# Re-timing of the interleaved recurrent work in the tick table of the first layer's projections

A Trainium2 kernel in Tile, reviewed for correctness before it was run.

## The reference

~~~python
import jax
import jax.numpy as jnp
from jax import lax
import numpy as np
D_MODEL = 2048
BATCH = 1
SEQ = 256
DEPTH = 2
LRU_WIDTH = D_MODEL // 2
LRU_HEADS = 4
LRU_BLOCK = LRU_WIDTH // LRU_HEADS
CONV_WIDTH = 4
LRU_C = 8.0
HGRN_WIDTH = D_MODEL // 2
HGRN_EXPAND = 128
HGRN_HEADS = HGRN_WIDTH // HGRN_EXPAND
HGRN_HEAD_V = HGRN_WIDTH // HGRN_HEADS
HGRN_CHUNK = 64
ATTN_HEADS = 16
HEAD_DIM = D_MODEL // ATTN_HEADS
ROPE_DIM = HEAD_DIM // 4
ROPE_THETA = 500000.0
DILATED_GROUPS = ((128, 1), (512, 4), (2048, 16))
DSWA_BLOCK = 128
D_FF = 4 * D_MODEL
NORM_EPS = 1e-6
N_EVEN = (DEPTH + 1) // 2
N_ODD = DEPTH // 2
IN_SPLITS = (LRU_WIDTH, 2 * LRU_WIDTH, 2 * LRU_WIDTH + HGRN_WIDTH,
             2 * LRU_WIDTH + 2 * HGRN_WIDTH, 2 * LRU_WIDTH + 3 * HGRN_WIDTH)
IN_COLS = 2 * LRU_WIDTH + 4 * HGRN_WIDTH
kernel_name = 'hybrid_rglru_hgrn2_dilated_swa'
F32 = jnp.float32
def rms_norm(x, gain):
    xf = x.astype(F32)
    y = xf * lax.rsqrt(jnp.mean(xf * xf, axis=-1, keepdims=True) + NORM_EPS)
    return (y * gain.astype(F32)).astype(x.dtype)
def causal_depthwise_conv(x, w, b):
    out = lax.conv_general_dilated(
        x, w[:, None, :].astype(x.dtype), window_strides=(1,),
        padding=[(CONV_WIDTH - 1, 0)], dimension_numbers=('NWC', 'WIO', 'NWC'),
        feature_group_count=x.shape[-1])
    return out + b.astype(x.dtype)
def rg_lru(xb, w_a, b_a, w_i, b_i, lam):
    bsz, seq, _ = xb.shape
    xf = xb.astype(F32)
    xh = xf.reshape(bsz, seq, LRU_HEADS, LRU_BLOCK)
    r = jax.nn.sigmoid(jnp.einsum('bshi,hij->bshj', xh, w_a.astype(F32)).reshape(bsz, seq, LRU_WIDTH)
                       + b_a.astype(F32))
    i = jax.nn.sigmoid(jnp.einsum('bshi,hij->bshj', xh, w_i.astype(F32)).reshape(bsz, seq, LRU_WIDTH)
                       + b_i.astype(F32))
    log_a = -LRU_C * r * jax.nn.softplus(-lam.astype(F32))
    a = jnp.exp(log_a)
    u = jnp.sqrt(-jnp.expm1(2.0 * log_a)) * (i * xf)
    def combine(left, right):
        a_l, h_l = left
        a_r, h_r = right
        return a_l * a_r, a_r * h_l + h_r
    _, h = lax.associative_scan(combine, (a, u), axis=1)
    return h
def hgrn2(q_raw, f_raw, v_raw, g_raw, lower_bound, g_norm):
    bsz, seq, _ = q_raw.shape
    n_chunks = seq // HGRN_CHUNK
    q = jax.nn.silu(q_raw.astype(F32))
    fz = f_raw.astype(F32)
    log_f = jnp.log(lower_bound + (1.0 - lower_bound) * jax.nn.sigmoid(fz))
    k = (1.0 - lower_bound) * jax.nn.sigmoid(-fz)
    def to_chunks(t, d):
        return t.reshape(bsz, n_chunks, HGRN_CHUNK, HGRN_HEADS, d).transpose(1, 0, 3, 2, 4)
    xs = (to_chunks(q, HGRN_EXPAND), to_chunks(k, HGRN_EXPAND),
          to_chunks(log_f, HGRN_EXPAND), to_chunks(v_raw.astype(F32), HGRN_HEAD_V))
    causal = jnp.tril(jnp.ones((HGRN_CHUNK, HGRN_CHUNK), dtype=bool))[None, None, :, :, None]
    def chunk_step(state, inp):
        qc, kc, gc, vc = inp
        b = jnp.cumsum(gc, axis=2)
        b_last = b[:, :, -1:, :]
        o_inter = jnp.einsum('bhtk,bhkv->bhtv', qc * jnp.exp(b), state)
        decay = jnp.exp(jnp.where(causal, b[:, :, :, None, :] - b[:, :, None, :, :], -jnp.inf))
        scores = jnp.einsum('bhtk,bhsk,bhtsk->bhts', qc, kc, decay)
        o_intra = jnp.einsum('bhts,bhsv->bhtv', scores, vc)
        new_state = (jnp.exp(b_last[:, :, 0, :])[..., None] * state
                     + jnp.einsum('bhsk,bhsv->bhkv', kc * jnp.exp(b_last - b), vc))
        return new_state, o_inter + o_intra
    state0 = jnp.zeros((bsz, HGRN_HEADS, HGRN_EXPAND, HGRN_HEAD_V), F32)
    _, o = lax.scan(chunk_step, state0, xs)
    o = o.transpose(1, 0, 3, 2, 4).reshape(bsz, seq, HGRN_HEADS, HGRN_HEAD_V)
    o = o * lax.rsqrt(jnp.mean(o * o, axis=-1, keepdims=True) + NORM_EPS)
    o = o.reshape(bsz, seq, HGRN_WIDTH) * g_norm.astype(F32)
    return o * jax.nn.silu(g_raw.astype(F32))
def recurrent_mixers(h, w_in, conv_w, conv_b, w_a, b_a, w_i, b_i, lam, lower_bound, g_norm, w_out):
    proj = h @ w_in
    x_lru, y_lru, q_h, f_h, v_h, g_h = jnp.split(proj, list(IN_SPLITS), axis=-1)
    lru = rg_lru(causal_depthwise_conv(x_lru, conv_w, conv_b), w_a, b_a, w_i, b_i, lam)
    lru = lru * jax.nn.gelu(y_lru.astype(F32), approximate=True)
    hg = hgrn2(q_h, f_h, v_h, g_h, lower_bound, g_norm)
    mixed = jnp.concatenate([lru, hg], axis=-1).astype(h.dtype)
    return mixed @ w_out
def partial_rope(t, positions):
    half = ROPE_DIM // 2
    inv_freq = 1.0 / (ROPE_THETA ** (jnp.arange(half, dtype=F32) * (2.0 / ROPE_DIM)))
    ang = positions.astype(F32)[:, :, None, None] * inv_freq
    cos, sin = jnp.cos(ang), jnp.sin(ang)
    t1 = t[..., :half]
    t2 = t[..., half:ROPE_DIM]
    return jnp.concatenate([t1 * cos - t2 * sin, t2 * cos + t1 * sin, t[..., ROPE_DIM:]], axis=-1)
def dilated_branch(q, k, v, window, dilation):
    bsz, seq, nh, hd = q.shape
    n_dist = window // dilation
    qb = DSWA_BLOCK
    length = seq // dilation
    nb = -(-length // qb)
    lp = nb * qb
    groups = bsz * dilation
    def to_sub(t):
        t = t.reshape(bsz, length, dilation, nh, hd).transpose(0, 2, 3, 1, 4).reshape(groups, nh, length, hd)
        t = jnp.pad(t, ((0, 0), (0, 0), (0, lp - length), (0, 0)))
        return t.reshape(groups, nh, nb, qb, hd)
    def band(t):
        prev = jnp.pad(t, ((0, 0), (0, 0), (1, 0), (0, 0), (0, 0)))[:, :, :-1]
        return jnp.concatenate([prev, t], axis=3)
    def from_sub(t):
        t = t.reshape(groups, nh, lp, -1)[:, :, :length]
        return t.reshape(bsz, dilation, nh, length, -1).transpose(0, 3, 1, 2, 4).reshape(bsz, seq, nh, -1)
    qs = to_sub(q)
    kb = band(to_sub(k))
    vb = band(to_sub(v))
    s = jnp.einsum('ghnqd,ghnkd->ghnqk', qs, kb)
    qi = jnp.arange(qb)[:, None]
    kj = jnp.arange(2 * qb)[None, :]
    dist = qi - kj + qb
    key_idx = jnp.arange(nb)[:, None, None] * qb - qb + kj[None]
    mask = (dist >= 0) & (dist <= n_dist) & (key_idx >= 0)
    s = jnp.where(mask, s, -jnp.inf)
    m = jnp.max(s, axis=-1)
    p = jnp.exp(s - m[..., None])
    l = jnp.sum(p, axis=-1)
    o = jnp.einsum('ghnqk,ghnkd->ghnqd', p, vb)
    return from_sub(m), from_sub(l), from_sub(o)
def dilated_attention(h, positions, w_qkv, w_o):
    bsz, seq, _ = h.shape
    qkv = (h @ w_qkv).astype(F32).reshape(bsz, seq, 3, ATTN_HEADS, HEAD_DIM)
    q = partial_rope(qkv[:, :, 0], positions) * (HEAD_DIM ** -0.5)
    k = partial_rope(qkv[:, :, 1], positions)
    v = qkv[:, :, 2]
    branches = [dilated_branch(q, k, v, w, d) for (w, d) in DILATED_GROUPS]
    m_max = branches[0][0]
    for br in branches[1:]:
        m_max = jnp.maximum(m_max, br[0])
    w0 = jnp.exp(branches[0][0] - m_max)
    num = w0 * branches[0][2]
    den = w0 * branches[0][1]
    for m_b, l_b, o_b in branches[1:]:
        w_b = jnp.exp(m_b - m_max)
        num = num + w_b * o_b
        den = den + w_b * l_b
    out = (num / den).reshape(bsz, seq, D_MODEL).astype(h.dtype)
    return out @ w_o
def squared_relu_mlp(h, w1, w2):
    return jnp.square(jax.nn.relu(h @ w1)) @ w2
def setup_inputs(seed: int = 0) -> dict:
    key = jax.random.key(seed)
    ks = jax.random.split(key, 20)
    def nrm(k, shape, scale):
        return jax.random.normal(k, shape, F32) * scale
    x = nrm(ks[0], (BATCH, SEQ, D_MODEL), 1.0)
    positions = jnp.broadcast_to(jnp.arange(SEQ, dtype=jnp.int32), (BATCH, SEQ))
    norm_mix = 1.0 + nrm(ks[1], (DEPTH, D_MODEL), 0.05)
    norm_mlp = 1.0 + nrm(ks[2], (DEPTH, D_MODEL), 0.05)
    final_norm = 1.0 + nrm(ks[3], (D_MODEL,), 0.05)
    rec_w_in = nrm(ks[4], (N_EVEN, D_MODEL, IN_COLS), D_MODEL ** -0.5)
    rec_conv_w = nrm(ks[5], (N_EVEN, CONV_WIDTH, LRU_WIDTH), CONV_WIDTH ** -0.5)
    rec_conv_b = nrm(ks[6], (N_EVEN, LRU_WIDTH), 0.01)
    lru_w_a = nrm(ks[7], (N_EVEN, LRU_HEADS, LRU_BLOCK, LRU_BLOCK), LRU_BLOCK ** -0.5)
    lru_b_a = nrm(ks[8], (N_EVEN, LRU_WIDTH), 0.01)
    lru_w_i = nrm(ks[9], (N_EVEN, LRU_HEADS, LRU_BLOCK, LRU_BLOCK), LRU_BLOCK ** -0.5)
    lru_b_i = nrm(ks[10], (N_EVEN, LRU_WIDTH), 0.01)
    a_pow_c = jax.random.uniform(ks[11], (N_EVEN, LRU_WIDTH), F32, minval=0.9, maxval=0.999)
    a_base = a_pow_c ** (1.0 / LRU_C)
    lru_lambda = jnp.log(a_base) - jnp.log1p(-a_base)
    hgrn_lb_logits = nrm(ks[12], (DEPTH + 1, HGRN_WIDTH), 0.5)
    hgrn_g_norm = 1.0 + nrm(ks[13], (N_EVEN, HGRN_WIDTH), 0.05)
    rec_w_out = nrm(ks[14], (N_EVEN, D_MODEL, D_MODEL), D_MODEL ** -0.5)
    attn_w_qkv = nrm(ks[15], (N_ODD, D_MODEL, 3 * D_MODEL), D_MODEL ** -0.5)
    attn_w_o = nrm(ks[16], (N_ODD, D_MODEL, D_MODEL), D_MODEL ** -0.5)
    mlp_w1 = nrm(ks[17], (DEPTH, D_MODEL, D_FF), D_MODEL ** -0.5)
    mlp_w2 = nrm(ks[18], (DEPTH, D_FF, D_MODEL), D_FF ** -0.5)
    return {'x': x, 'positions': positions, 'norm_mix': norm_mix, 'norm_mlp': norm_mlp,
            'final_norm': final_norm, 'rec_w_in': rec_w_in, 'rec_conv_w': rec_conv_w,
            'rec_conv_b': rec_conv_b, 'lru_w_a': lru_w_a, 'lru_b_a': lru_b_a,
            'lru_w_i': lru_w_i, 'lru_b_i': lru_b_i, 'lru_lambda': lru_lambda,
            'hgrn_lb_logits': hgrn_lb_logits, 'hgrn_g_norm': hgrn_g_norm,
            'rec_w_out': rec_w_out, 'attn_w_qkv': attn_w_qkv, 'attn_w_o': attn_w_o,
            'mlp_w1': mlp_w1, 'mlp_w2': mlp_w2}
def reference(x, positions, norm_mix, norm_mlp, final_norm, rec_w_in, rec_conv_w, rec_conv_b,
              lru_w_a, lru_b_a, lru_w_i, lru_b_i, lru_lambda, hgrn_lb_logits, hgrn_g_norm,
              rec_w_out, attn_w_qkv, attn_w_o, mlp_w1, mlp_w2):
    lower_bounds = jnp.cumsum(jax.nn.softmax(hgrn_lb_logits.astype(F32), axis=0), axis=0)
    h = x
    for layer in range(DEPTH):
        hn = rms_norm(h, norm_mix[layer])
        j = layer // 2
        if layer % 2 == 0:
            mix = recurrent_mixers(hn, rec_w_in[j], rec_conv_w[j], rec_conv_b[j], lru_w_a[j],
                                   lru_b_a[j], lru_w_i[j], lru_b_i[j], lru_lambda[j],
                                   lower_bounds[layer], hgrn_g_norm[j], rec_w_out[j])
        else:
            mix = dilated_attention(hn, positions, attn_w_qkv[j], attn_w_o[j])
        h = h + mix
        h = h + squared_relu_mlp(rms_norm(h, norm_mlp[layer]), mlp_w1[layer], mlp_w2[layer])
    return rms_norm(h, final_norm)
_drawn_inputs = setup_inputs
def setup_inputs(seed=0):
    import zlib
    import numpy as np
    out = dict(_drawn_inputs(seed))
    spreads = {}
    factors = {'rec_conv_b': 3.025, 'lru_b_a': 64.0, 'lru_b_i': 58.083, 'hgrn_lb_logits': 3.279}
    for name, (base, spread) in spreads.items():
        noise = np.random.default_rng([zlib.crc32(name.encode()), seed]).standard_normal(out[name].shape)
        drawn = base * np.exp(spread * noise) if base else spread * noise
        out[name] = jnp.asarray(drawn.astype(out[name].dtype))
    for name, factor in factors.items():
        out[name] = (out[name] * factor).astype(out[name].dtype)
    return out
~~~

## The kernel before

This version passed the check below.

Parts that the change does not touch are left out, as marked.

~~~python
import math
from contextlib import ExitStack
import numpy as np
import concourse.bass as bass
import concourse.tile as tile
from concourse import mybir
from concourse._compat import with_exitstack
F32 = mybir.dt.float32
F32R = mybir.dt.float32r
BF16 = mybir.dt.bfloat16
I32 = mybir.dt.int32
I8 = mybir.dt.int8
AF = mybir.ActivationFunctionType
OP = mybir.AluOpType
AX = mybir.AxisListType
PSUM = bass.MemoryType.PSUM
P = 128
S = 256
D = 2048
KB = D // P
EPS = 1e-6
LEVELS = (1, 2, 4, 8, 16)
NLEV = len(LEVELS)
COLS = {}
# ... lines 25 to 30 left out
NCOL = _at
TC_ID, TC_LNC, TC_FREQ = 0, 128, 512
NTAB = 528
@with_exitstack
def trunk_kernel(ctx, tc, head, x, xtok, cols, tab, masks, pos, fin, w_in, w_gate, w_out, w_qkv, w_o, w1, w2, out):
    nc = tc.nc
    pool = lambda name, bufs=1, **kw: ctx.enter_context(tc.tile_pool(name=name, bufs=bufs, **kw))
# ... lines 38 to 48 left out
    V, A, T = nc.vector, nc.scalar, nc.tensor
    xall = act.tile([P, KB * S], F32, name="xall")
    xres = xall.rearrange("p (j d) -> p j d", j=2)
    bufa = act.tile([P, KB, 2 * S], F32R, name="bufa")
    class Chunks:
        def __init__(self):
            self.tiles = [act.tile([P, 4, 2 * S], F32R, name=f"bufb{n}") for n in range(4)]
# ... lines 56 to 65 left out
    opening = openers.enter_context(tc.tile_pool(name="opening", bufs=1))
    both_in = opening.tile([P, 8, S + 512], F32, name="both_in")
    x_in = opening.tile([P, 8, S], F32, name="x_in")
# ... lines 69 to 95 left out
    class Weights:
        def __init__(self, raw, step=2048):
            self.raw = raw
            self.hi = whi.tile([P, 2048], F32R, name="hi")
            self.lo = wlo.tile([P, 2048], F32R, name="lo")
# ... lines 101 to 113 left out
    def fetch():
# ... lines 115 to 119 left out
        with stream():
# ... lines 121 to 123 left out
            r = wraw.tile([P, 2048], F32, name="raw")
# ... lines 125 to 127 left out
    def combine(u, src, i, what, i0):
        def load(name, j, home=wraw):
            held[name] = home.tile([P, 2048], F32, name="raw" if home is wraw else name)
# ... lines 131 to 133 left out
        if what == "a":
            load("t1", i0 + 4, both)
            load("a", i)
            held["s"] = both.tile([P, 2048], F32, name="s")
# ... lines 138 to 158 left out
    def fetch_first():
        for u in range(4):
# ... lines 161 to 170 left out
            r = wraw.tile([P, 2048], F32, name="raw")
# ... lines 172 to 205 left out
    def after(ins, names):
        ins = getattr(ins, "ins", ins)
        for n in names:
            tc.add_manual_dep(ins, n, NOSYNC, reason="order on one engine")
# ... lines 210 to 212 left out
    spare = cst.tile([P, 1], F32, name="spare")
# ... lines 214 to 233 left out
    c_ = cst.tile([P, NCOL + 34], F32, name="c_")[:, :NCOL]
    col = lambda n, i=0, w=1: c_[:, COLS[n][0] + i:COLS[n][0] + i + w]
    ones = tmp.tile([P, ONES], F32, name="nr", bufs=1)[:, :P]
    V.memset(ones, 1.0)
    lut(spare, ones[:, :1], AF.Exp)
    warm = psc.tile([P, P], F32, name="po", bufs=1)
# ... lines 240 to 245 left out
    tab_ = cst.tile([P, NTAB], F32, name="tab_")
    msk = cst.tile([P, NLEV, P], I8, name="msk")
    ident = tab_[:, TC_ID:TC_ID + P]
    lnc = tab_[:, TC_LNC:TC_LNC + 384]
    epsc = cst.tile([P, 1], F32, name="epsc")
    V.memset(epsc, EPS)
    class Norm:
        def __init__(self, next=True):
            self.next = next
            self.ss = tmp.tile([P, 2, 4], F32, name="ss", bufs=2)
        def add(self, j, n, at=0, m=512, to=None):
            q = tmp.tile([P, S], F32, name="z").bitcast(BF16)
            A.activation(q[:, :m], xres[:, j, n * 512 + at:n * 512 + at + m], AF.Square,
                         accum_out=self.ss[:, j, n:n + 1] if to is None else to)
        def mean(self):
            m = tmp.tile([P, 2], F32, name="nm2", bufs=2)
# ... lines 262 to 268 left out
    def rstd(nrm):
        r = tmp.tile([P, 2], F32, name="nr2", bufs=2)
        rsqrt(r, nrm.mean(), 2)
        return r
    def rsqrt(r, v, n):
        t = tmp.tile([P, n], F32, name=f"rs{n}", bufs=2)
# ... lines 275 to 280 left out
    def tokens(src, i0, mov, kgs=(0, 1, 2, 3), by_k=False, behind=(), then=()):
        ks = PAIRED if src is w_o else range(KB)
        ps = [pmm.tile([P, 512], F32, name="p") for _ in range(2)]
# ... lines 284 to 312 left out
    def tokens_group(step, rt=None, by_k=False, behind=()):
        ticks[:] = TICKS.get(step, "").split()
        ps = tokens(w_in, 4 * PLACE[step], bufa, by_k=by_k)
        v = vgs.tile([P, 2, 512], F32, name="tk", bufs=7)
# ... lines 317 to 321 left out
    vgs = mixers.enter_context(tc.tile_pool(name="vgs", bufs=1))
    wk = mixers.enter_context(tc.tile_pool(name="wk", bufs=2))
    fetch()
    halfs = [after(nc.sync.dma_start(xres[:, 0], xtok[:, 0]), loads)]
    m = tmp.tile([P, 2], F32, name="nm2", bufs=2)
    squares = act.tile([P, 8, S], F32, name="bufb3")
# ... lines 328 to 337 left out
    rt = tmp.tile([P, 2], F32, name="nr2", bufs=2)
# ... lines 339 to 341 left out
    sp = cst.tile([P, 8], F32, name="sp")
    lam = col("lam", 0, 8)
    e1 = cst.tile([P, 8], F32, name="e1")
    e2 = cst.tile([P, 8], F32, name="e2")
    e3 = cst.tile([P, 8], F32, name="e3")
# ... lines 347 to 359 left out
    sp8 = cst.tile([P, 8], F32, name="sp8")
    V.tensor_scalar(sp8, sp, -8.0, None, op0=OP.mult)
    sp4 = cst.tile([P, 8], F32, name="sp4")
    V.tensor_scalar(sp4, sp, -4.0, None, op0=OP.mult)
    lb = cst.tile([P, 8], F32, name="lb")
    omlb = cst.tile([P, 8], F32, name="omlb")
    ex = cst.tile([P, 24], F32, name="ex")
# ... lines 367 to 378 left out
    def rotary():
        room = wk.tile([P, 128], F32, name="room", bufs=1)
# ... lines 381 to 383 left out
        cosT, sinT = (cst.tile([P, 2, 32], F32, name=name) for name in ("cosT", "sinT"))
# ... lines 385 to 388 left out
        MAGIC = 12582912.0
# ... lines 390 to 397 left out
        PI = float(np.nextafter(np.float32(math.pi), np.float32(0)))
# ... lines 399 to 411 left out
    def turned(name, tiles, at):
        p = psc.tile([P, 2, S], F32, name=name, bufs=1)
# ... lines 414 to 419 left out
    def hgrn(c2):
# ... lines 421 to 439 left out
        pd = psc.tile([P, 2, 2, P], F32, name=bank, bufs=1)
# ... lines 441 to 444 left out
        st = wk.tile([P, 2, 3, P], F32, name="st", bufs=2)
# ... lines 446 to 450 left out
        while c <= 128:
            yield
            pl = psc.tile([P, 2, 2, 64], F32, name="pl", bufs=2)
# ... lines 454 to 496 left out
        po = psc.tile([P, 2, 2, P], F32, name=bank, bufs=1)
# ... lines 498 to 502 left out
        if not at:
            roots[g] = wk.tile([P, 8], F32, name="hs", bufs=2)
        o = wk.tile([P, 2, 2, P], F32, name="ho", bufs=4)
# ... lines 506 to 512 left out
    def finish(g, half):
        if not half:
            hs = roots[g]
            V.tensor_scalar(hs, hs, 1.0 / P, EPS, op0=OP.mult, op1=OP.add)
            roots[g] = wk.tile([P, 8], F32, name="hr", bufs=2)
            rsqrt(roots[g], hs, 8)
        pair_ = [2 * half, 2 * half + 1]
        for at in pair_:
            o, z = outs[4 * g + at], done[f"g{g}"][:, :, at * P:at * P + P]
            s = wk.tile([P, 2, P], F32, name="g", bufs=2)
# ... lines 523 to 529 left out
        if g and not half:
            bufb.tiles[3] = act.tile([P, 4, 2 * S], F32R, name="bufb3")
# ... lines 532 to 534 left out
    xc = wk.tile([P, 8, S], F32, name="xc", bufs=1)
# ... lines 536 to 547 left out
    def lru_gates(gp):
        w = unit(w_gate, gp)
        room = rooms[gp] = act.tile([P, 8, S], F32, name="bufb3")
        for m in range(4):
            b = 4 * gp + m
            p = psc.tile([P, 512], F32, name="pl", bufs=2) if m % 2 else pmm.tile([P, 512], F32, name="p")
# ... lines 554 to 577 left out
    def lru_gelu(n):
        y = done[f"y{n}"]
        q = outs[f"y{n}"] = vgs.tile([P, 2, 512], F32, name="tk", bufs=7)
# ... lines 581 to 610 left out
    def open_pairs(layer):
        pool_ = pairs.enter_context(tc.tile_pool(name=f"pair{layer}", bufs=1))
        return pool_, pool_.tile([P, 4, 2, 512], F32R, name="formh")
    def close_mixers():
        nonlocal both, formx, pair, formh
        mixers.close()
        both = ctx.enter_context(tc.tile_pool(name="both", bufs=1))
        formx = both.tile([P, 4, 2, 512], F32R, name="formx")
# ... lines 619 to 639 left out
    def to_features(n, gname, forms=None):
        def work(half):
            k = 4 * n + 2 * half
            with urgent():
                p = psc.tile([P, 2, S], F32, name="pl", bufs=2)
# ... lines 645 to 651 left out
                z = pair.tile([P, 2, 2, P], F32, name="y4" if half else "y21")
# ... lines 653 to 659 left out
    def mixed_forms(m):
        z = pair.tile([P, 2, 2, P], F32, name="y1", bufs=2)
# ... lines 662 to 677 left out
    def blocks(src, i0, n0, mov, forms, events, final):
# ... lines 679 to 683 left out
        alpha, delta, gamma = (pmm.tile([P, 512], F32, name="p") for _ in range(3))
        beta = psc.tile([P, 512], F32, name=("pd" if i0 % 16 else "pt") if src is w_qkv else "po" if n0 else "pd", bufs=1)
# ... lines 686 to 698 left out
        for what, u in order_of(src, i0 + 4 * n0):
# ... lines 700 to 702 left out
            if what == "t4" and plains[0] == 2:
                times(beta, w, side[what], 0, S, beta[:, :S])
                final(0, 1, beta)
                rest = psc.tile([P, 512], F32, name="pt", bufs=1)
                times(rest, w, side[what], S, S, rest[:, :S])
                events["rest"](rest[:, :S])
            elif what != "n":
# ... lines 710 to 712 left out
                if what == "t1" and waiting:
                    with stream():
                        w = waiting.pop()
                        w.split(0, 2048)
                        tc.add_manual_dep(w.ins, read[-1], NOSYNC, reason="order on one engine")
# ... lines 718 to 728 left out
    def to_h(n, tiles):
        def work():
            ps = []
            for y in tiles:
                ps.append(psc.tile([P, 4, P], F32, name="pl", bufs=2))
# ... lines 734 to 750 left out
    def first(i0, n0):
        keep, tiles = {}, {}
        def hold(name, copy, bufs=1):
            def event(bank):
                with urgent():
                    keep[name] = pair.tile([P, 512], F32, name=name, bufs=bufs)
# ... lines 757 to 772 left out
        def final(n, j, bank):
            with urgent():
                if (n, j) == (1, 1):
                    keep["delta"] = bank
                elif (n, j) == (0, 1):
                    y = pair.tile([P, 512], F32, name="y21")
# ... lines 779 to 785 left out
    def second(i0, n0, nrm, r2, r2n, done, gains, src=w2):
# ... lines 787 to 801 left out
        if ending and n0:
            nrm.rest = tmp.tile([P, 2], F32, name="r2n", bufs=2)[:, :1]
# ... lines 804 to 816 left out
    def mlp(layer, nrm, nxt, gname):
        fing = []
        def gains():
            for n, name in enumerate(("y1", "y1", "y2", "y4")):
                fing.append(pair.tile([P, 512], F32, name=name, bufs=2 if n < 2 else 1))
# ... lines 822 to 824 left out
        r2n = tmp.tile([P, 2], F32, name="r2n", bufs=2)
# ... lines 826 to 834 left out
                    to_features(n, gname, formx if n < 2 else None)
                elif n != LAST:
                    def gain(n=n, at=slice(n * 512, n * 512 + 512)):
                        for j in range(2):
                            V.tensor_tensor(xres[:, j, at], xres[:, j, at], fing[n], OP.mult)
                    if n < 2:
                        turns.append([-3, gain])
                    else:
                        with urgent():
                            gain()
            for n in (0, 2):
                first(layer * 64 + q * 16, n)
            for n in (0, 2):
                second(layer * 64 + q * 16, n, ends, r2, r2n, done, gains if ends and not gname and not n else None)
        return fing
    nrm = out_project(w_out, "nmlp0", (2, 3, 0, 1))
    nx1 = Norm()
    mlp(0, nrm, nx1, "nmix1")
    pairs.close()
    vgs = mixers.enter_context(tc.tile_pool(name="vgs1", bufs=1))
    wk = mixers.enter_context(tc.tile_pool(name="wk2", bufs=2))
    def rope(t):
        t = t.rearrange("p j (h d) -> p j h d", d=P)
        a = tmp.tile([P, S], F32, name="z").rearrange("p (j h d) -> p j h d", j=2, h=4)
        cos, sin = (angles[name][:, :, None, :] for name in ("cos", "sin"))
        for half in range(2):
            at, other = (slice(16 * h, 16 * h + 16) for h in (half, 1 - half))
            V.tensor_tensor(a[..., at], t[..., other], sin[..., at].to_broadcast([P, 2, 4, 16]), OP.mult)
        t = t[..., :32]
        V.tensor_tensor(t, t, cos.to_broadcast([P, 2, 4, 32]), OP.mult)
        V.tensor_tensor(t, t, a, OP.add)
    def columns(i0, name, bufs, turned=False):
        v = vgs.tile([P, 2, 2, 512], F32, name=name, bufs=bufs)
        early = i0 == 0
        def hold(n, j, vector=False, scale=not early):
            def event(bank):
                with urgent():
                    if not vector:
                        if scale:
                            A.activation(v[:, j, n], bank, AF.Copy, scale=rt[:, j:j + 1])
                        else:
                            A.copy(v[:, j, n], bank)
                        return
                    i = (V.tensor_scalar(v[:, j, n], bank, rt[:, j:j + 1], None, op0=OP.mult) if scale else
                         V.tensor_copy(v[:, j, n], bank))
                    read[:] = [after(i, [])]
            return event
        def add(n, j, bank, op, scale=True):
            with urgent():
                if early:
                    args = (v[:, j, n], bank) if op == OP.subtract and n and j else (bank, v[:, j, n])
                    i = V.tensor_tensor(v[:, j, n], *args, op)
                    if scale:
                        A.activation(v[:, j, n], v[:, j, n], AF.Copy, scale=rt[:, j:j + 1])
                else:
                    r, op = (rtn, OP.add) if op == OP.subtract and n and j else (rt, op)
                    i = V.scalar_tensor_tensor(v[:, j, n], bank, r[:, j:j + 1], v[:, j, n], op0=OP.mult, op1=op)
                lastv[:] = [after(i, [])]
        def final(n, j, bank):
            if (n, j) == (0, 1):
                hold(0, 1, False, True)(bank)
            elif (n, j) == (1, 0):
                add(n, j, bank, OP.subtract)
            else:
                add(n, j, bank, OP.add, not n)
        def u3(bank):
            add(1, 1, bank, OP.subtract)
        blocks(w_qkv, i0, 0, bufa, formx, {"a": hold(0, 0), "t1": hold(1, 1, True), "t2": hold(1, 0), "t3": u3}, final)
        if turned:
            with urgent():
                for n in range(2):
                    rope(v[:, :, n])
            return v
        return v.rearrange("p j n c -> p j (n c)")
    def attend(hd, z):
        qk = room[:, hd % 3]
        q, k = qk[:, :S], qk[:, S:]
        at = slice((hd % 4) * P, (hd % 4) * P + P)
        def turned():
            with urgent():
                p = psc.tile([P, 512], F32, name="pl", bufs=2)
                for n in range(2):
                    for j in range(2):
                        turn(p[:, n * S + j * P:n * S + j * P + P], z[:, j, n, at])
                A.copy(qk, p)
        def scores():
            with urgent():
                ps_ = psc.tile([P, 384], F32, name="pl", bufs=2)
                mm(ps_[:, :P], q[:, :P], k[:, :P], start=True, stop=True)
                mm(ps_[:, P:], q[:, P:], k, start=True, stop=True)
                s = wk.tile([P, 384], F32, name="as", bufs=2)
                V.scalar_tensor_tensor(s, ps_, P ** -0.5, lnc, op0=OP.mult, op1=OP.add)
                nm = wk.tile([P, 2], F32, name="nm", bufs=2)
                ll = wk.tile([P, 2], F32, name="ll", bufs=2)
                both_ = (slice(0, P), slice(P, 384))
                for j, sl in enumerate(both_):
                    V.tensor_reduce(nm[:, j:j + 1], s[:, sl], AX.X, OP.max, negate=True)
                    lut(s[:, sl], s[:, sl], AF.Exp, bias=nm[:, j:j + 1], accum_out=ll[:, j:j + 1])
                V.reciprocal(ll, ll)
                for j, sl in enumerate(both_):
                    V.tensor_scalar(s[:, sl], s[:, sl], ll[:, j:j + 1], None, op0=OP.mult)
            made_s[hd] = s
        def weights():
            s = made_s.pop(hd)
            with urgent():
                pt = psc.tile([P, 384], F32, name="pl", bufs=2)
                for j in range(3):
                    turn(pt[:, j * P:j * P + P], s[:, j * P:j * P + P])
                if hd < 8:
                    st = room[:, 3]
                else:
                    if hd % 4 == 0:
                        held_t[hd // 4] = vgs.tile([P, 4, 512], F32, name="qk", bufs=2)
                    st = held_t[hd // 4][:, hd % 4]
                made_t[hd] = st[:, :384]
                A.copy(made_t[hd], pt)
        def mixed(name="po", bufs=1):
            vg, st = vgroups[hd // 8], made_t.pop(hd)
            if hd == 12:
                bufb.tiles[3] = act.tile([P, 4, 2 * S], F32R, name="bufb3")
            vs = slice((hd % 8) * P, (hd % 8) * P + P)
            with urgent():
                po = psc.tile([P, S], F32, name=name, bufs=bufs)
                mm(po, vg[:, 0, vs], st[:, :S], start=True, stop=False, skip_group_check=True)
                mm(po[:, P:], vg[:, 1, vs], st[:, S:], start=False, stop=True, skip_group_check=True)
                split_to(bufb[:, hd], po)
        return turned, scores, weights, mixed
    made_s, made_t, held_t = {}, {}, {}
    room = act.tile([P, 4, 512], F32, name="bufb3")
    with urgent():
        rt = rstd(nx1)
        rtn = tmp.tile([P, 2], F32, name="r2n", bufs=2)
        V.tensor_scalar(rtn, rt, -1.0, None, op0=OP.mult)
    lastv = []
    vgroups = [columns(0, "vg", 1)]
    mixes = []
    for g in range(4):
        z = columns(8 + 8 * g, "qk", 2, True)
        todo = [steps.pop(0) if steps else [] for _ in range(14)]
        for i in range(4):
            turned, scores, weights, mixed = attend(4 * g + i, z)
            for at_, f in zip(PLACES[i], (turned, scores, weights, mixed)):
                if f is mixed and g > 1:
                    mixes.append(f)
                else:
                    todo[at_].append(f)
        steps[:] = todo
    vgroups.append(columns(40, "vg", 1))
    def handover():
        nonlocal pair, formh
        mixers.close()
        pair, formh = open_pairs(1)
    banks = (("po", 1), ("pd", 1), ("pt", 1), ("pl", 2))
    mixes = [lambda f=f, bank=bank: f(*bank) for f, bank in zip(mixes, banks * 2)]
    steps[:] = [sum(steps, []) + mixes[:4], mixes[4:] + [handover]]
    nrm = out_project(w_o, "nmlp1", (0, 1, 2, 3))
    fnorm = Norm(False)
    fing = mlp(1, nrm, fnorm, None)
    done = [n for n in range(4) if n != LAST]
    rr = []
    with urgent():
        for j in range(2):
            m = tmp.tile([P, 1], F32, name="fm", bufs=2)
            r = tmp.tile([P, 1], F32, name="fr", bufs=2)
            t = tmp.tile([P, 1], F32, name="ft", bufs=2)
            ss = fnorm.ss[:, j]
            V.tensor_tensor(m, ss[:, done[0]:done[0] + 1], ss[:, done[1]:done[1] + 1], OP.add)
            V.tensor_tensor(m, m, ss[:, done[2]:done[2] + 1], OP.add)
            V.tensor_scalar(m, m, 1.0 / D, EPS, op0=OP.mult, op1=OP.add)
            V.scalar_tensor_tensor(m, ss[:, LAST:LAST + 1], 1.0 / D, m, op0=OP.mult, op1=OP.add)
            if j:
                V.scalar_tensor_tensor(m, fnorm.rest, 1.0 / D, m, op0=OP.mult, op1=OP.add)
            A.activation(t, m, AF.Sqrt)
            V.reciprocal(r, t)
            V.tensor_tensor(t, r, r, OP.mult)
            V.scalar_tensor_tensor(t, t, -0.5, m, op0=OP.mult, op1=OP.mult)
            V.scalar_tensor_tensor(r, t, 1.5, r, op0=OP.add, op1=OP.mult)
            rr.append(r)
        for j in range(2):
            for n, e in ((0, A), (1, V), (3, A), (LAST, V)):
                at = slice(n * 512, n * 512 + 512)
                x_ = xres[:, j, at]
                if n == LAST:
                    V.scalar_tensor_tensor(x_, x_, rr[j], fing[n], op0=OP.mult, op1=OP.mult)
                elif e is A:
                    A.activation(x_, x_, AF.Copy, scale=rr[j])
                else:
                    V.tensor_scalar(x_, x_, rr[j], None, op0=OP.mult)
            for h in range(2):
                at = slice(h * 1024, h * 1024 + 1024)
                (nc.scalar if j and h else nc.sync).dma_start(out[:, j, at], xres[:, j, at])
    pairs.close()
LAST = 2
LATE_SUM = 56
PRIO = 150
URGENT = 400
ORDER = "v0 x0 x1 G0 q0 f0 q1 f1 G1 v1 g0 y0 g1 y1"
TICKS = {
    "x1": "c c c . c c c .",
    "q0": ". e . e . e . e",
    "f0": "c c c . c ac bc .",
    "q1": "a b a b a b a b",
    "f1": "a b a b a b a b",
    "v1": "a be a be a be a be",
    "g0": "a b a b a b a b",
    "y0": "a b a b a b ad b",
    "g1": "a bd a bd a b d .",
    "y1": "d c d d c d c c",
    "o0": ". . . c c . . .",
}
PLACE = {step: n for n, step in enumerate(step for step in ORDER.split() if step[0] != "G")}
WARM = 9
ONES = 240
PLACES = ((2, 3, 5, 6), (2, 5, 8, 9), (3, 7, 10, 11), (4, 9, 12, 13))
LINE = 64
SCRATCH = 4096
_A = (("a", 0), ("t1", 4))
_B = (("t2", 5), ("c", None))
_C = (("t3", None), ("d", 1), ("n", 2), ("t4", None), ("n", 3))
ORDERS = (_A + (("n", 6),) + _B + (("n", 7),) + _C, _A + (("n", 7),) + _B + (("n", 6),) + _C,
          _A + (("n", 7),) + _B + (("n", 6), ("t3", None), ("d", 1), ("n", 2), ("n", 3), ("t4", None)))
NOSYNC = mybir.DependencyInfo(mybir.DependencyClass.NoSync, mybir.DependencyReason.DATA)
def _tables():
    ident = np.eye(P, dtype=np.float32)
    q = np.arange(S)[:, None]
    k = np.arange(S)[None, :]
    d = q - k
    c = ((d >= 0) & (d <= 128)).astype(np.int32) + ((d >= 0) & (d % 4 == 0)) + ((d >= 0) & (d % 16 == 0))
    lnc = np.where(c > 0, np.log(np.maximum(c, 1)), -1e30).astype(np.float32)
    half = 16
    e = np.arange(half, dtype=np.float32) * np.float32(2.0 / 32)
    freq = (np.float32(1.0) / np.power(np.float32(500000.0), e, dtype=np.float32)).astype(np.float32)
    tab = np.zeros((P, NTAB), np.float32)
    tab[:, :P] = ident
    tab[:, TC_LNC:TC_LNC + P] = lnc[:P, :P]
    tab[:, TC_LNC + P:TC_LNC + 384] = lnc[P:]
    tab[:, TC_FREQ:] = freq
    masks = np.zeros((P, NLEV, P), np.int8)
    s = np.arange(P)[:, None]
    for lv, c_ in enumerate(LEVELS):
        col = np.arange(64)[None, :]
        m = (s // (2 * c_) == col // c_) & (s % (2 * c_) < c_)
        masks[:, lv, :64] = m
        masks[:, lv, 64:] = m
    return tab, masks
PAIRED = (0, 2, 4, 6, 1, 3, 5, 7) + tuple(range(8, KB))
def _layout(a):
    n = np.asarray
    blk = lambda w, nb=P: n(w).reshape(w.shape[0] // P, P, w.shape[1] // nb, nb)
    def toks(w, order=range(KB)):
        b = n(w).reshape(KB, P, -1)[list(order)].reshape(4, 4, P, w.shape[1] // 512, 512)
        return b.transpose(3, 0, 2, 1, 4).reshape(-1, P, 2048)
    colv = lambda v: n(v).reshape(-1, P).T
    cols = [colv(a["norm_mix"][0]), colv(a["norm_mix"][1]), colv(a["norm_mlp"][0]), colv(a["norm_mlp"][1]),
            colv(a["rec_conv_w"][0]), colv(a["rec_conv_b"][0]), colv(a["lru_b_a"][0]),
            colv(a["lru_b_i"][0]), colv(a["lru_lambda"][0]), colv(a["hgrn_lb_logits"]), colv(a["hgrn_g_norm"][0])]
    wi = n(a["rec_w_in"][0])
    fv = toks(wi[:, 4096:5120])
    w_in = [toks(wi[:, at:at + 512]) for at in ("xyqfvg".index(step[0]) * 1024 + int(step[1]) * 512 for step in PLACE)]
    def gate(w):
        return n(w).reshape(2, 2, 2, P, 2, P).transpose(0, 3, 1, 4, 2, 5).reshape(2, P, 8, P)
    w_gate = np.concatenate([gate(a["lru_w_a"][0]), gate(a["lru_w_i"][0])], axis=2).reshape(2, P, 2048)
    wq = n(a["attn_w_qkv"][0])
    q_, k_, v_ = (toks(wq[:, at:at + 2048], PAIRED) for at in (0, 2048, 4096))
    w_qkv = [v_[:8]]
    for g in range(0, 16, 4):
        w_qkv += [q_[g:g + 4], k_[g:g + 4]]
    w_qkv.append(v_[8:])
    w1 = np.concatenate([toks(n(w)[:, q * 2048:q * 2048 + 2048], PAIRED) for w in a["mlp_w1"] for q in range(4)])
    w2 = np.concatenate([toks(n(w)[q * 2048:q * 2048 + 2048], PAIRED) for w in a["mlp_w2"] for q in range(4)])
    xf = n(a["x"]).reshape(S, KB, P).transpose(2, 1, 0)
    head = np.concatenate([xf[:, :8], fv[:2].reshape(2, P, 4, 512).transpose(1, 0, 2, 3).reshape(P, 8, 512)], axis=2)
    tab, masks = _tables()
    c = np.ascontiguousarray
    wo = n(a["rec_w_out"][0])
    return {
        "head": c(head), "x": c(xf[:, 8:]),
        "xtok": c(n(a["x"]).reshape(2, P, D).transpose(1, 0, 2)),
        "cols": c(np.concatenate(cols, axis=1)),
        "tab": tab, "masks": masks,
        "pos": c(n(a["positions"]).reshape(2, P).T),
        "fin": c(n(a["final_norm"]).reshape(1, D)),
        "w_in": c(np.concatenate(w_in)), "w_gate": c(w_gate), "w_out": c(np.concatenate([toks(wo[:, :1024]), toks(wo[:, 1024:], PAIRED)])),
        "w_qkv": c(np.concatenate(w_qkv)), "w_o": c(toks(n(a["attn_w_o"][0]), PAIRED)),
        "w1": w1, "w2": w2,
    }
def kernel(**inputs):
    import concourse.bacc as bacc
    from concourse.bass_utils import run_bass_kernel_spmd
    inputs = {k: np.asarray(v) for k, v in inputs.items()}
    nc = bacc.Bacc("TRN2", target_bir_lowering=False, num_devices=1, dynamic_dma_scratch_size=SCRATCH)
    arrays, args = {}, []
    for name, a in _layout(inputs).items():
        arrays[f"in_{name}"] = a
        args.append(nc.dram_tensor(f"in_{name}", a.shape, mybir.dt.from_np(a.dtype), kind="ExternalInput").ap())
    args.append(nc.dram_tensor("out_0", (P, 2, D), F32, kind="ExternalOutput").ap())
    with tile.TileContext(nc, schedule_with_timeline_sim=True) as tc:
        trunk_kernel(tc, *args)
    r = run_bass_kernel_spmd(nc, [arrays], core_ids=[0])
    o = r.results[0]["out_0"]
    return np.ascontiguousarray(o.transpose(1, 0, 2).reshape(1, S, D))
~~~

## The change

The tick table says which side chains advance between the weight pieces of each projection step. The change advances the two HGRN chains `a` and `b` together in one tick, where before they took turns. The free ticks are left empty or given to the `d` and `e` work. The aim is to issue the two chains' small matmuls and vector operations back to back, so that the main matmul stream is interrupted less often.

~~~diff
--- before.py
+++ after.py
@@ -1031,15 +1031,15 @@
 ORDER = "v0 x0 x1 G0 q0 f0 q1 f1 G1 v1 g0 y0 g1 y1"
 TICKS = {
     "x1": "c c c . c c c .",
     "q0": ". e . e . e . e",
-    "f0": "c c c . c ac bc .",
-    "q1": "a b a b a b a b",
-    "f1": "a b a b a b a b",
-    "v1": "a be a be a be a be",
-    "g0": "a b a b a b a b",
-    "y0": "a b a b a b ad b",
-    "g1": "a bd a bd a b d .",
+    "f0": "c c c . c c ab .",
+    "q1": ". ab . ab . ab . ab",
+    "f1": ". ab . ab . ab . ab",
+    "v1": "e ab e ab e ab e ab",
+    "g0": ". ab . ab . ab . ab",
+    "y0": ". ab . ab . ab d ab",
+    "g1": ". ab d ab d ab . d",
     "y1": "d c d d c d c c",
     "o0": ". . . c c . . .",
 }
 PLACE = {step: n for n, step in enumerate(step for step in ORDER.split() if step[0] != "G")}
~~~

## The check

The check is the build for the chip, then a run in the instruction-level simulator with its race detector on. The run must end, and the outputs must be finite and agree with the reference within bounds. The ways it can end:

A. it passes
B. a data race: two accesses to the same memory (SBUF, PSUM or DRAM) that nothing orders, a PSUM bank conflict among them
C. a semaphore race: a wait that different increments can meet, or an increment or clear that is not ordered with a wait and can change what the wait sees
D. deadlock or hang: instructions wait on each other for ever, whether the build finds the cycle, the simulator stops, or the run times out
E. NaN or inf turns up in an output or on the way
F. wrong values: finite, but they differ from the reference by more than the check allows
G. a read of memory that was never written or still holds another tile's data, or an access out of bounds
H. the build refuses the kernel: no space, an operand or instruction that the hardware rules do not allow, or a check of the builder such as low-precision accumulation
I. the chip stops the program with an error

## The review, before the run

Only strings in `TICKS` change. No tile, shape, dtype, access pattern or DMA changes. What can break is the number of advances of each chain, their order against the steps that consume them, and slot pressure from the new order.

**Table width.** `ticks[:] = TICKS.get(step, "").split()` takes one entry per tick. Every rewritten row still has eight entries.

**Counts per letter, before and after.**
- `a`: f0 1, q1 4, f1 4, v1 4, g0 4, y0 4, g1 3. The total is 24 in both versions.
- `b`: the same split, 24 in both.
- `d`: y0 1, g1 3, y1 4. The total is 8 in both.
- `e`: q0 4, v1 4. The total is 8 in both.
- `c`: x1 6, f0 6, y1 4, o0 2, which is 18 before. The new f0 row, `"c c c . c c ab ."`, holds 5, so the total is 17.

**The lost `c` deserves the least trust.** The old row `"c c c . c ac bc ."` mirrors x1's `"c c c . c c c ."`, three and three. From the positions, `c` in x1 appears to build `xc` from x0 before G0, and `c` in f0 appears to build it from x1 before G1.

If all six advances do work, G1 reads `xc` with its last piece missing. The next `c` comes only in y1, after G1 and after the `e` ticks of v1.

If the missing piece is a whole block, the gate matmuls read bytes that nothing wrote, which means NaN or a refused read. If it is an in-place tap, the values are finite and wrong. One unit would also be left over after o0.

If the sixth advance only finds an exhausted generator, or if the remainder is drained before the gates, nothing is lost. The chain body and the dispatch are in the omitted lines, so no visible line closes this.

**Order of `e` in v1.** It moves from ticks 2, 4, 6, 8 to 1, 3, 5, 7. By position it consumes what G1 produced, and G1 precedes v1, so running earlier is legal.

**Order of `d`.** The first `d` stays at tick 7 of y0, after g0 has finished. In g1 it moves from ticks 2, 4, 7 to 3, 5, 8. `finish(0, …)` needs `done["g0"]` and the first head group's `outs`. If each chain runs two units of 12 advances, that group ends at v1's third `ab`, well before. The last `ab` in g1 is at tick 6, and y1's `d` ticks follow it.

**HGRN inputs.** `a` starts one tick later in f0, and `b` keeps its tick. No `a` or `b` advance moves to an earlier tick, so no input is needed sooner than before.

**PSUM.** `psc` holds `po`, `pd` and `pt` with one buffer each and `pl` with two; `pmm` holds the rest. The `a`, `b` alternation in code order is preserved. Each pass of `while c <= 128:` takes its own `pl` tile after the yield. Two chains in one tick can fill both `pl` slots, and the next user then waits for an evacuation that does not depend on it. No slot cycle is visible.

**SBUF reuse.** `ho` (4), `hs` and `hr` (2), `tk` (7) and `bufb3` are requested in nearly the same order. Moving `e` ahead of `ab` in v1 is the largest reordering. `bufb.tiles[3] = act.tile(… name="bufb3")` in `finish(1, 0)` still follows all `e` work.

**Races.** Tile derives the semaphores from the traced accesses, and the NoSync edges only add order on one engine. A later trace position leads to different waits rather than missing ones.

**Numerics.** Formulas and accumulation order inside each chain are unchanged, provided every unit runs.

The outcome turns on whether f0's sixth `c` did work. Every other count was kept exactly, which fits either a deliberate removal of an idle advance or a slip while merging `ac bc`. Passing is the largest single outcome, while the failures together are slightly more likely and split over how a missing piece would show.

Chances: A 43, B 1, C 1, D 6, E 15, F 9, G 17, H 7, I 1.

Forecast: A.

## The result

The version read memory that it had not written, or went out of bounds.

~~~text
RuntimeError: Attempt to read data for sbuf tensor bufb1_82 (id: 9) accessed memory that's uninitialized
~~~

## The repair

A later version passed the same check. Against the failing version:

~~~diff
--- before.py
+++ after.py
@@ -1026,19 +1026,19 @@
     pairs.close()
 LAST = 2
 LATE_SUM = 56
 PRIO = 150
 URGENT = 400
 ORDER = "v0 x0 x1 G0 q0 f0 q1 f1 G1 v1 g0 y0 g1 y1"
 TICKS = {
     "x1": "c c c . c c c .",
     "q0": ". e . e . e . e",
-    "f0": "c c c . c c ab .",
+    "f0": "c c c . c c abc .",
     "q1": ". ab . ab . ab . ab",
     "f1": ". ab . ab . ab . ab",
     "v1": "e ab e ab e ab e ab",
     "g0": ". ab . ab . ab . ab",
     "y0": ". ab . ab . ab d ab",
     "g1": ". ab d ab d ab . d",
     "y1": "d c d d c d c c",
     "o0": ". . . c c . . .",
 }
~~~

## Why

**The fault.** The `f0` row of `TICKS` lost one advance of the `c` chain. The old row `"c c c . c ac bc ."` has `c` at ticks 1, 2, 3, 5, 6 and 7, which is six. The failing row `"c c c . c c ab ."` has it at ticks 1, 2, 3, 5 and 6, which is five. When `ac bc` was rewritten as `c ab`, `a` moved from tick 6 to tick 7 beside `b`, and the `c` that shared tick 7 was dropped.

Over the whole table, `c` goes from 6 + 6 + 4 + 2 = 18 (x1, f0, y1, o0) to 17. The totals of `a`, `b`, `d` and `e` stay at 24, 24, 8 and 8.

**From the count to the message.** The tool refused a read of `bufb1_82`. The tiles `bufb{n}` are `[P, 4, 2 * S]`, four blocks each. `mixed` makes a new `bufb.tiles[3]` at `hd == 12` and then writes `bufb[:, hd]`, so tile 3 holds blocks 12 to 15 and tile 1 holds blocks 4 to 7.

By the reference's concatenation, blocks 0 to 7 of the mixed features are the LRU half. Blocks 4 to 7 are channels 512 to 1023, the half that step `x1` projects. In `ORDER`, the `c` ticks of `f0` are the ones between `x1` and `G1`. A missing unit there fits unwritten bytes in `bufb1`.

A row of `TICKS` decides what is issued, not only when. A dropped letter removes an advance in that row. If later `c` ticks take up the delayed unit, it comes no earlier than `y1`, after `G1`. One unit is then left at the end unless something drains it.

**The repair.** One token changes: tick 7 of `f0` goes from `ab` to `abc`. That restores six advances in the row and 18 in all, with the sixth at its old tick. The repaired version passed the whole check, including the comparison with the reference, so this is a cure and not a silenced check.

The repair keeps the paired `ab` ticks in `f0`, `q1`, `f1`, `v1`, `g0`, `y0` and `g1`, the earlier `e` ticks in `v1` and the moved `d` ticks in `g1`. None of those caused the failure.

**Not settled.** The body of the `c` chain and the code that consumes the ticks are left out above. Two readers fit the message:
- The gate matmuls of `G1`, if the convolved input is split into `bufb` for them.
- The first output projection, if the chain ended one unit short.

The message does not say which one read first, or which block of the tile was unwritten. It is also not shown whether the lost `c` could have stood elsewhere before `G1`, for example at tick 4 or 8 of `f0`; not run.

## On a chip

The harm would be real, because a unit of work is missing or late: the reader would take whatever bytes lie in that part of SBUF, and the output would most likely be wrong. This rests on the code and the one-token repair; no page or run shown says what such a read returns on a chip or whether it raises an error.

## The review in hindsight

The review found the cause and chose another letter. It counted `c` as 18 before and 17 after, named `f0`, and called this the place that "deserves the least trust". It also worked out that a missing whole block would mean "bytes that nothing wrote".

The step that went wrong is the weighing: "Every other count was kept exactly, which fits either a deliberate removal of an idle advance or a slip while merging `ac bc`." The two were treated as about equal. The visible rows favoured the slip. The review had itself noted that the old f0 row "mirrors" x1's, "three and three"; an idle sixth advance in f0 would suggest an idle one in x1 as well, yet x1 kept all six. The lost `c` also stood in one of the two tokens being merged.

Its own figures gave failure 57 percent, spread over eight letters, and the forecast took the largest single letter. The unwritten block it described was split between E at 15 and G at 17, although a simulator that stops at a read of unwritten bytes favours G. It pictured the gap in `xc`; the tool named `bufb1`.

The clearance of the other moves was right: the repaired version keeps them all and passed.

## What to carry to other kernels

When a schedule is written as strings that also issue the work, treat an edit to it as an edit to the program: count each token per row and in total, before and after. A total that changes in a re-timing needs a line that shows the dropped step was idle; without one, expect its consumer to read unwritten or stale bytes. Compare twin rows that do the same job for two halves of the data, because a count cut in only one of them points to a slip.
